# A change to a kernel

A Trainium2 kernel in Tile. Each change is traced through the code before it is run; then its result is given, and at the end why.

## The inputs

From the reference program:

~~~python
D_MODEL = 1024
BATCH = 1
SEQ = 1024
DEPTH = 2
DEC_BATCH = 8
DEC_SEQ = 4
PAST_LEN = 1024
PAGE_SIZE = 128
H_A = 4
DK_A = 32
DV_A = 64
RET_CHUNK = 128
RET_THETA = 10000.0
H_B = 8
KV_B = 2
G_B = H_B // KV_B
HD_B = 64
WINDOW = 128
ROPE_THETA = 500000.0
ROT_B = HD_B // 4
W_C = 256
POOL_WINDOWS = (2, 4, 8, 16)
N_POOL = 4
GC = W_C // N_POOL
POOL_HIST = 15
H_D = 4
DK_D = 64
DV_D = 64
HGRN_CHUNK = 16
W_A = H_A * DV_A
W_B = H_B * HD_B
W_D = H_D * DV_D
N_BRANCH = 4
BRANCH_WIDTHS = (W_A, W_B, W_C, W_D)
W_MIX = W_A + W_B + W_C + W_D
IN_WIDTHS = (
    H_A * DK_A, H_A * DK_A, W_A, W_A,
    H_B * HD_B, KV_B * HD_B, KV_B * HD_B, W_B,
    W_C, W_C,
    H_D * DK_D, H_D * DK_D, W_D, W_D,
    N_BRANCH * D_MODEL,
)
D_IN = sum(IN_WIDTHS)
EPS = 1e-6
kernel_name = "hybrid_gated_parallel_decoder_step"
_drawn_inputs = setup_inputs
def setup_inputs(seed: int = 0) -> dict:
    key = jax.random.key(seed)
    ks = jax.random.split(key, 17)
    def nrm(k, shape, s):
        return jax.random.normal(k, shape, jnp.float32) * s
    return {
        "x_prompt": nrm(ks[0], (BATCH, SEQ, D_MODEL), 1.0),
        "x_sample": nrm(ks[1], (DEC_BATCH, DEC_SEQ, D_MODEL), 1.0),
        "state_ret": nrm(ks[2], (DEPTH, DEC_BATCH, H_A, DK_A, DV_A), 0.5),
        "cache_swa_k": nrm(ks[3], (DEPTH, DEC_BATCH, WINDOW, KV_B, HD_B), 1.0),
        "cache_swa_v": nrm(ks[4], (DEPTH, DEC_BATCH, WINDOW, KV_B, HD_B), 1.0),
        "state_pool": nrm(ks[5], (DEPTH, DEC_BATCH, POOL_HIST, W_C), 1.0),
        "state_hgrn": nrm(ks[6], (DEPTH, DEC_BATCH, H_D, DK_D, DV_D), 0.5),
        "w_in": nrm(ks[7], (DEPTH, D_MODEL, D_IN), D_MODEL ** -0.5),
        "w_branch": nrm(ks[8], (DEPTH, W_MIX, D_MODEL), (W_MIX // N_BRANCH) ** -0.5),
        "w_out": nrm(ks[9], (DEPTH, D_MODEL, D_MODEL), D_MODEL ** -0.5),
        "g_pre": 1.0 + nrm(ks[10], (DEPTH, D_MODEL), 0.1),
        "g_post": 1.0 + nrm(ks[11], (DEPTH, D_MODEL), 0.1),
        "attn_sink": nrm(ks[12], (DEPTH, H_B), 0.5),
        "w_pool": nrm(ks[13], (DEPTH, N_POOL, GC, GC), GC ** -0.5),
        "pool_scale": 1.0 + nrm(ks[14], (DEPTH, W_C), 0.1),
        "g_hgrn": 1.0 + nrm(ks[15], (DEPTH, W_D), 0.1),
        "lower_bounds": nrm(ks[16], (DEPTH, H_D * DK_D), 0.1),
    }
def setup_inputs(seed=0):
    import zlib
    import numpy as np
    out = dict(_drawn_inputs(seed))
    spreads = {}
    factors = {'attn_sink': 8.0}
    for name, (base, spread) in spreads.items():
        noise = np.random.default_rng([zlib.crc32(name.encode()), seed]).standard_normal(out[name].shape)
        drawn = base * np.exp(spread * noise) if base else spread * noise
        out[name] = __import__('jax').numpy.asarray(drawn.astype(out[name].dtype))
    for name, factor in factors.items():
        out[name] = (out[name] * factor).astype(out[name].dtype)
    return out
~~~

## The kernel

This version passes the check below. Parts that the changes do not touch are left out, as marked.

~~~python
import math
from contextlib import ExitStack
import numpy as np
import concourse.bass as bass
import concourse.tile as tile
from concourse import mybir
F32 = mybir.dt.float32
F32R = mybir.dt.float32r
U8 = mybir.dt.uint8
AF = mybir.ActivationFunctionType
ALU = mybir.AluOpType
AX = mybir.AxisListType
DEPTH = 2
DM = 1024
SEQ = 1024
NB = 8
NS = 4
T = SEQ + NB * NS
KT = DM // 128
CH = [(0, 400), (400, 400), (800, 256)]
EPS = 1e-6
NEG = -1e30
RD, RA, RB = 1.0, 0.8, 0.85
T_QD, T_FD, T_ID, T_UC, T_ZC, T_QA, T_KA, T_VA, T_ZD, T_QB, T_KB, T_VB, T_ZA, T_ZB, T_G = (
    0, 2, 4, 6, 8, 10, 11, 12, 14, 16, 20, 21, 22, 24, 28)
CV = (4, 4, 4, 4, 0, 0, 0, 0)
NX, XM = 2, (1, 4)
BR_NK = {"A": 2, "B": 4, "C": 2, "D": 2}
BR_OFF = {"A": 0, "B": 2, "C": 6, "D": 8}
BR_IDX = {"A": 0, "B": 1, "C": 2, "D": 3}
def build(tc, nc, I, O):
    ctx = ExitStack()
    with ctx, tc.manual_schedule(engines={mybir.EngineType.PE}):
        _build(ctx, tc, nc, I, O)
def _build(ctx, tc, nc, I, O):
    cp = ctx.enter_context(tc.tile_pool(name="cp", bufs=1))
    vp = ctx.enter_context(tc.tile_pool(name="vp", bufs=17))
    np_ = ctx.enter_context(tc.tile_pool(name="np", bufs=5))
    wp = ctx.enter_context(tc.tile_pool(name="wp", bufs=10))
    hp = ctx.enter_context(tc.tile_pool(name="hp", bufs=12))
    wt = ctx.enter_context(tc.tile_pool(name="wt", bufs=2))
    sm = ctx.enter_context(tc.tile_pool(name="sm", bufs=14))
    pp = ctx.enter_context(tc.tile_pool(name="pp", bufs=3, space=bass.MemoryType.PSUM))
    pm = ctx.enter_context(tc.tile_pool(name="pm", bufs=5, space=bass.MemoryType.PSUM))
    dr = ctx.enter_context(tc.tile_pool(name="dr", bufs=1, space=bass.MemoryType.DRAM))
    def V(dt=F32, name="v"):
        return vp.tile([128, 2, T], dt, tag="v", name=name)
    def N(n=400, dt=F32, name="n"):
        return np_.tile([128, n], dt, tag="n", name=name)
    def W(shape=(128, 512), dt=F32, name="w"):
        return wp.tile(list(shape), dt, tag="w", name=name)
    def H(shape=(128, 256), dt=F32, name="h"):
        return hp.tile(list(shape), dt, tag="h", name=name)
    def S(n, name="s"):
        return sm.tile([128, n], F32, tag="s", name=name)
    def PP(shape, name="ps"):
        return pp.tile(list(shape), F32, tag="p", name=name)
    def PM(shape, name="pq"):
        return pm.tile(list(shape), F32, tag="m", name=name)
    mm = nc.tensor.matmul
    vec = nc.vector
    act = nc.scalar
    gp = nc.gpsimd
    dma = nc.sync.dma_start
    ident = cp.tile([128, 128], F32, name="ident")
    blk1 = cp.tile([128, 128], F32R, name="blk1")
    blk1f = blk1.bitcast(F32)
    one = cp.tile([128, 128], F32, name="one")
    eps = cp.tile([128, 1], F32, name="eps")
    lvm = cp.tile([128, 4, 64], U8, name="lvm")
    vec.memset(eps, EPS)
    vec.memset(one, 1.0)
    xv = [V(F32, "xv") for _ in range(4)]
    def load_x(c):
        c0, n = CH[c]
        for k in range(4):
            dma(xv[k][:, :, c0:c0 + n], I["x"][:, 2 * k:2 * k + 2, c0:c0 + n])
    load_x(2)
    def load_consts():
        dma(ident, I["ident"])
        lvf = W((128, 256), F32, "lvf")
        dma(lvf, I["lvm"].rearrange("p a b -> p (a b)"))
        vec.tensor_copy(lvm.rearrange("p a b -> p (a b)"), lvf)
        b0 = W((128, 128), F32, "b0")
        dma(b0, I["blk"])
        vec.tensor_copy(blk1, b0)
        dma(lbt, I["lower"])
        for p in range(2):
            mx = S(1, "lbm")
            vec.tensor_reduce(mx, lbt[:, p, :], axis=AX.X, op=ALU.max, negate=True)
            ex = S(DEPTH, "lbe")
            act.activation(ex, lbt[:, p, :], AF.Exp, bias=mx)
            su = S(1, "lbs")
            vec.tensor_reduce(su, ex, axis=AX.X, op=ALU.add)
            vec.reciprocal(su, su)
            vec.tensor_scalar(ex, ex, su, None, op0=ALU.mult)
            for l in range(1, DEPTH):
                vec.tensor_add(ex[:, l:l + 1], ex[:, l:l + 1], ex[:, l - 1:l])
            for l in range(DEPTH):
                vec.tensor_sub(lb[:, l, p:p + 1], ex[:, l:l + 1], ex[:, 0:1])
        vec.tensor_scalar(omlb, lb, -1.0, 1.0, op0=ALU.mult, op1=ALU.add)
        for t_, n_ in ((gpost, "gpost"), (psc, "psc"), (ghg, "ghg"), (sink, "sink"), (sinks, "sinks")):
            dma(t_, I[n_])
        dma(bm, I["bm"])
        yield
    lbt = cp.tile([128, 2, DEPTH], F32, name="lbt")
    lb = cp.tile([128, DEPTH, 2], F32, name="lb")
    omlb = cp.tile([128, DEPTH, 2], F32, name="omlb")
    gpre = cp.tile([128, DEPTH, KT], F32, name="gpre")
    gpost = cp.tile([128, DEPTH, KT], F32, name="gpost")
    psc = cp.tile([128, DEPTH, 2], F32, name="psc")
    ghg = cp.tile([128, DEPTH, 2], F32, name="ghg")
    sink = cp.tile([128, DEPTH, 8], F32, name="sink")
    sinks = cp.tile([128, DEPTH, 2], F32, name="sinks")
    dma(gpre, I["gpre"])
    bm = cp.tile([32, 8], F32, name="bm")
    xmid = dr.tile([128, KT, T], F32, name="xmid")
    oA = dr.tile([128, DEPTH, 2, T], F32, name="oA")
    wend = []
    weights = {}
    wseq, wpos, wnext = [], {}, [0]
    def plan_w(key, src, n):
        wpos[key] = len(wseq)
        wseq.append((key, src, n))
    def load_w(key, src, n):
        if n <= 512:
            raw, hi, lo = W((128, n), F32, "br"), W((128, n), F32R, "bh"), W((128, n), F32R, "bl")
        else:
            raw = wt.tile([128, n], F32, tag="r", name="wr", bufs=1)
            hi = wt.tile([128, n], F32R, tag="h", name="wh", bufs=2)
            lo = wt.tile([128, n], F32R, tag="l", name="wl", bufs=2)
        dma(raw, src)
        act.copy(hi, raw)
        vec.tensor_sub(lo, raw, hi.bitcast(F32))
        weights[key] = (hi.rearrange("p (k m) -> p k m", m=128), lo.rearrange("p (k m) -> p k m", m=128))
    def prefetch(n):
        while wnext[0] < min(n, wend[-1]):
            load_w(*wseq[wnext[0]])
            wnext[0] += 1
    def get_w(key):
        if key in wpos:
            prefetch(wpos[key] + 1)
        return weights.pop(key)
    def load_halves(hi, lo, src):
        for h in range(2):
            sl = slice(512 * h, 512 * h + 512)
            raw = W((128, 512), F32, "wor")
            dma(raw, src[:, sl])
            act.copy(hi[:, sl], raw)
            vec.tensor_sub(lo[:, sl], raw, hi[:, sl].bitcast(F32))
    def load_v(key, src):
        v = V(F32R, "wv").rearrange("p a b -> p (a b)")
        hi, lo = v[:, 0:1024], v[:, 1024:2048]
        load_halves(hi, lo, src)
        weights[key] = [x.rearrange("p (k m) -> p k m", m=128) for x in (hi, lo)]
    def mm3(ps, w, n, hi, lo, nk):
        whi, wlo = w
        for k in range(nk):
            mm(ps, whi[:, k, :], hi(k), start=(k == 0), stop=False)
            mm(ps, whi[:, k, :], lo(k), start=False, stop=False)
            mm(ps, wlo[:, k, :], hi(k), start=False, stop=(k == nk - 1))
    def split(dhi, dlo, src):
        act.copy(dhi, src)
        vec.tensor_sub(dlo, src, dhi.bitcast(F32))
    def rms_rstd(ssum, n):
        ps = PM((128, n), "msps")
        mm(ps, one, ssum, start=True, stop=True)
        act.activation(ssum, ps, AF.Sqrt, bias=eps, scale=1.0 / DM)
        vec.reciprocal(ssum, ssum)
    def norm_stats(n, xk, rs):
        ps = PM((128, n), "msps")
        for k in range(KT):
            sq = W((128, n), F32, "sq")
            act.activation(sq, xk(k), AF.Square)
            mm(ps, one, sq, start=(k == 0), stop=(k == KT - 1))
        yield
        act.activation(rs, ps, AF.Sqrt, bias=eps, scale=1.0 / DM)
        vec.reciprocal(rs, rs)
    def norm_apply(l, c, xk, rs, hT):
        c0, n = CH[c]
        for k in range(KT):
            xs = xk(k)
            (gp if k % 2 else vec).tensor_mul(xs, xs, rs)
            hi = hT[0][k // 2][:, k % 2, c0:c0 + n]
            lo = hT[1][k // 2][:, k % 2, c0:c0 + n]
            g = gpre[:, l, k:k + 1]
            act.activation(hi, xs, AF.Copy, scale=g)
            vec.scalar_tensor_tensor(lo, xs, g, hi.bitcast(F32), op0=ALU.mult, op1=ALU.subtract)
            if k % 2:
                yield
    def new_hT():
        return ([V(F32R, "hhi") for _ in range(4)], [V(F32R, "hlo") for _ in range(4)])
    def pack(n, count, dt, name):
        per = 2 * T // n
        out = []
        while count - len(out) >= per or (count - len(out)) * n > 512:
            t = V(dt, name).rearrange("p a b -> p (a b)")
            out += [t[:, i * n:(i + 1) * n] for i in range(min(per, count - len(out)))]
        while len(out) < count:
            out.append(W((128, n), dt, name))
        return out
    def kview(tiles, c0, n):
        return lambda k: tiles[k // 2][:, k % 2, c0:c0 + n]
    class Layer:
        pass
    def w_in_src(l, t):
        return I["w_in"][l, t]
    def w_br_src(l, i, m):
        o, k = BR_OFF[i], BR_NK[i]
        return I["w_br"][l, m][:, o * 128:(o + k) * 128]
    def swap_rope(raw, dst, tab, mask, n):
        sh = N(n, F32, "ropesh")
        vec.stream_shuffle(sh, raw, mask)
        gp.tensor_mul(sh, sh, tab[:, 1, :])
        vec.tensor_mul(dst, raw, tab[:, 0, :])
        vec.tensor_add(dst, dst, sh)
    MASK_A = [(i + 16) % 32 for i in range(32)]
    MASK_B = [8 + i for i in range(8)] + [i for i in range(8)] + list(range(16, 32))
    def head_norm(src, g):
        prev = None
        items = [(p, c0, n) for p in range(2) for c0, n in CH]
        for it in items + [None]:
            if prev is not None:
                (p, c0, n), sq, (qh, ql) = prev
                v = src[:, p, c0:c0 + n]
                ps = PM((128, n), "hn")
                mm(ps, blk1, qh, start=True, stop=False)
                mm(ps, blk1, ql, start=False, stop=True)
                act.activation(sq, ps, AF.Sqrt, bias=eps, scale=1.0 / 64)
                vec.reciprocal(sq, sq)
                if g is None:
                    vec.tensor_mul(v, v, sq)
                else:
                    vec.scalar_tensor_tensor(v, v, g[p], sq, op0=ALU.mult, op1=ALU.mult)
            if it is not None:
                p, c0, n = it
                sq = W((128, n), F32, "hsq")
                act.activation(sq, src[:, p, c0:c0 + n], AF.Square)
                qh, ql = W((128, n), F32R, "hqh"), W((128, n), F32R, "hql")
                act.copy(qh, sq)
                gp.tensor_sub(ql, sq, qh.bitcast(F32))
                prev = (it, sq, (qh, ql))
            yield
    def mix_D(l, Q, F, VT):
        SBD = H((128, 2, 128), F32, "SBD")
        sc = W((128, 2, 2, 128), F32, "scD")
        Ql = W((128, 4, 2, 64), F32, "Ql")
        for t in [SBD, sc]:
            gp.memset(t, 0.0)
        LV = (4, 8, 16, 32)
        def delta_prep(Qj, Fj, K, nb):
# ... lines 252 to 272 left out
        def delta_mm(prs, nb):
            out = []
            for prh, prl in prs:
                ps = PM((128, nb, 10), "dps")
                psf = ps.rearrange("p n s -> p (n s)")
                mm(psf, blk1, prh, start=True, stop=False)
                mm(psf, blk1, prl, start=False, stop=True)
                out.append(ps)
            return out
        def delta_out(pss, Vj, nb):
            v4 = Vj.rearrange("p a (n f) -> p a n f", f=4)
            tmp = H((128, 2, nb, 4), F32, "dtmp")
            for p, ps in enumerate(pss):
                t6 = H((128, nb, 6), F32, "dt6")
                vec.tensor_mul(tmp[:, p], ps[:, :, 0:4], v4[:, p])
                o = 0
                for d in range(1, 4):
                    vec.tensor_mul(t6[:, :, o:o + 4 - d], ps[:, :, 4 + o:8 + o - d], v4[:, p, :, 0:4 - d])
                    o += 4 - d
                gp.tensor_add(tmp[:, p, :, 1:4], tmp[:, p, :, 1:4], t6[:, :, 0:3])
                gp.tensor_add(tmp[:, p, :, 2:4], tmp[:, p, :, 2:4], t6[:, :, 3:5])
                gp.tensor_add(tmp[:, p, :, 3:4], tmp[:, p, :, 3:4], t6[:, :, 5:6])
            return tmp
        def double(P, Sx, h, n):
            Pv = P.rearrange("p a (n f) -> p (a n) f", f=2 * h)
            Sv = Sx.rearrange("p a (n f) -> p (a n) f", f=2 * h)
            nb = 2 * n // (2 * h)
            vec.tensor_mul(Sv[:, :, 0:h], Sv[:, :, 0:h], Pv[:, :, 2 * h - 1:2 * h].to_broadcast([128, nb, h]))
            vec.tensor_mul(Pv[:, :, h:2 * h], Pv[:, :, h:2 * h], Pv[:, :, h - 1:h].to_broadcast([128, nb, h]))
        class Chunk:
            pass
        def views(s0, n):
            return Q[:, :, s0:s0 + n], F[:, :, s0:s0 + n], VT[:, :, s0:s0 + n]
        def prep1(j):
            c = Chunk()
            c.j = j
            c.Q, c.F, c.V = views(128 * j, 128)
            c.K = H((128, 2, 128), F32, "Kd")
            c.P = H((128, 2, 128), F32, "Pd")
            c.S = H((128, 2, 128), F32, "Sd")
            vec.tensor_scalar(c.K, c.F, -1.0, 1.0, op0=ALU.mult, op1=ALU.add)
            gp.tensor_copy(c.P, c.F)
            gp.memset(c.S, 1.0)
            c.pr = delta_prep(c.Q, c.F, c.K, 32)
            return c
# ... lines 318 to 335 left out
        def scores(c):
            X = [PM((128, 4, 2, 64), f"X{i}") for i in range(2)]
            for li in range(4):
                for p in range(2):
                    for h2 in range(2):
                        sl = slice(64 * h2, 64 * h2 + 64)
                        mm(X[h2][:, li, p, :], c.Kl[li // 2][sl, li % 2, p, :], Ql[sl, li, p, :], start=True, stop=True)
            Y = [PM((128, 2, 64), f"Y{i}") for i in range(2)]
            for p in range(2):
                for h2 in range(2):
                    sl = slice(64 * h2, 64 * h2 + 64)
                    mm(Y[h2][0:64, p, :], c.L[sl, 1, p, :], c.L[sl, 0, p, :], start=True, stop=True)
            for h2 in range(2):
                act.copy(sc[0:64, :, h2, 64:128], Y[h2][0:64])
            for li, h in enumerate(LV):
                mk = lvm[:, li:li + 1, :].to_broadcast([128, 2, 64]).rearrange("p a (n f) -> p a n f", f=h)
                for h2 in range(2):
                    dst = sc[:, :, h2, :].rearrange("p a (n f) -> p a n f", f=2 * h)[:, :, :, h:2 * h]
                    vec.copy_predicated(dst, mk, X[h2][:, li].rearrange("p a (n f) -> p a n f", f=h))
            tp = PM((128, 2, 256), "tpD")
            for p in range(2):
                nc.tensor.transpose(tp[:, 0, p * 128:(p + 1) * 128], c.V[:, p, :], ident)
            for p in range(2):
                nc.tensor.transpose(tp[:, 1, p * 128:(p + 1) * 128], c.S[:, p, :], ident)
            c.vn = H((128, 256), F32, "vnD")
            c.kdn = H((128, 256), F32, "kdnD")
            act.copy(c.vn, tp[:, 0])
            act.copy(c.kdn, tp[:, 1])
        def outs(c):
            j = c.j
# ... lines 366 to 377 left out
            for p in range(2):
                for h2 in range(2):
                    sl = slice(64 * h2, 64 * h2 + 64)
                    if j:
                        vec.scalar_tensor_tensor(SBD[sl, p, sl], SBD[sl, p, sl], c.last[sl, p:p + 1], kvp[sl, p, :],
                                                 op0=ALU.mult, op1=ALU.add)
                    else:
                        vec.tensor_copy(SBD[sl, p, sl], kvp[sl, p, :])
# ... lines 386 to 415 left out
        K = H((128, 2, 32), F32, "Kd")
        P = H((128, 2, 32), F32, "Pd")
        Sx = H((128, 2, 32), F32, "Sd")
        vec.tensor_scalar(K, Fj, -1.0, 1.0, op0=ALU.mult, op1=ALU.add)
        gp.tensor_copy(P, Fj)
        gp.memset(Sx, 1.0)
        prs = delta_prep(Qj, Fj, K, 8)
        double(P, Sx, 1, 32)
        double(P, Sx, 2, 32)
        vec.tensor_mul(Sx, K, Sx)
        Qd = H((128, 2, 2, 32), F32, "Qds")
        gp.memset(Qd, 0.0)
        for h2 in range(2):
            sl = slice(64 * h2, 64 * h2 + 64)
# ... lines 430 to 434 left out
        for p in range(2):
            nc.tensor.transpose(tp[0:32, 0, p * 128:(p + 1) * 128], Vj[:, p, :], ident)
            nc.tensor.transpose(tp[0:32, 1, p * 128:(p + 1) * 128], Sx[:, p, :], ident)
        vk = W((32, 2, 256), F32, "vkD")
        act.copy(vk, tp[0:32])
        ops = PM((64, 2, 8, 2, 4), "opsDs")
        for p in range(2):
# ... lines 442 to 445 left out
        for p in range(2):
# ... lines 447 to 449 left out
            for h2 in range(2):
                a = p * 128 + 64 * h2
                vm = W((32, 8, 64), F32, "vmD")
                vec.tensor_mul(vm, vk[:, 0:1, a:a + 64].to_broadcast([32, 8, 64]),
                               bm.unsqueeze(2).to_broadcast([32, 8, 64]))
                vms.append(vm)
        yield
        for p in range(2):
            kvp = PM((128, 512), "kvDs")
            for h2 in range(2):
                a = p * 128 + 64 * h2
                mm(kvp[64 * h2:64 * h2 + 64, :], vk[:, 1, a:a + 64], vms[2 * p + h2].rearrange("p b e -> p (b e)"),
                   start=True, stop=True)
            pl = P[:, p, :].rearrange("p (b t) -> p b t", t=4)[:, :, 3:4].to_broadcast([128, 8, 64])
            vec.tensor_mul(St[p], St[p], pl)
            vec.tensor_add(St[p], St[p], kvp.rearrange("p (b e) -> p b e", e=64))
# ... lines 466 to 468 left out
    def mix_C(l, U, CX):
# ... lines 470 to 473 left out
        wb = H((128, 2, 128), F32, "wpool")
        gp.memset(wb, 0.0)
        for t in range(2):
            for g in range(2):
# ... lines 478 to 482 left out
        for t in range(2):
            X, Y = CX[:, 0, :], CX[:, 1, :]
# ... lines 485 to 490 left out
            xs, ys = H((128, 8, 20), F32, "xs"), H((128, 8, 20), F32, "ys")
            def dbl(dst, src, sh, sl):
                vec.tensor_add(dst[sl, sh:SEQ], src[sl, sh:SEQ], src[sl, 0:SEQ - sh])
                vec.tensor_copy(dst[sl, 0:sh], src[sl, 0:sh])
            def dbs(dst, src, sh, lo, sl):
                vec.tensor_add(dst[sl, :, lo:20], src[sl, :, lo:20], src[sl, :, lo - sh:20 - sh])
            a, lo_, hi_ = slice(0, 128), slice(0, 64), slice(64, 128)
            dbl(X, u, 1, a)
# ... lines 499 to 510 left out
            yield
            for sl, src, srs in ((lo_, X, xs), (hi_, Y, ys)):
                i16 = W((128, 16), F32, "i16")
                vec.tensor_mul(i16[sl], src[sl, 0:16], inv[sl, t, :])
                vec.tensor_sub(X[sl, 0:16], i16[sl], u[sl, 0:16])
                vec.scalar_tensor_tensor(X[sl, 16:SEQ], src[sl, 16:SEQ], iw[sl, t:t + 1], u[sl, 16:SEQ],
                                         op0=ALU.mult, op1=ALU.subtract)
                vec.scalar_tensor_tensor(X[sl, SEQ:T].rearrange("p (b t) -> p b t", t=4), srs[sl, :, 16:20],
                                         iw[sl, t:t + 1], ex[sl, :, 16:20], op0=ALU.mult, op1=ALU.subtract)
            yield
            for c0, n in CH:
                ps = PM((128, n), "psC")
                mm(ps, wb[:, t, :], X[:, c0:c0 + n], start=True, stop=True)
                act.activation(u[:, c0:c0 + n], ps, AF.Copy, scale=psc[:, l, t:t + 1])
            yield
    def mix_A(l, QK, VT):
# ... lines 527 to 532 left out
        SBD = H((128, 256), F32, "SBDA")
        qb = H((128, 2, 128), F32, "qBD")
        gp.memset(SBD, 0.0)
        gp.memset(qb, 0.0)
        class Chunk:
            pass
        def prep(j):
            c = Chunk()
            c.j, s0 = j, 128 * j
            c.V, c.q, c.k = VT[:, :, s0:s0 + 128], QK[:, 0, s0:s0 + 128], QK[:, 1, s0:s0 + 128]
            for h in range(4):
                sl = slice(32 * h, 32 * h + 32)
                gp.tensor_copy(qb[sl, h % 2, :], c.q[sl])
            c.qd = H((128, 128), F32, "qdA")
            gp.tensor_mul(c.qd, c.q, qk[:, 0, :])
            return c
        def scores(c):
            sps = [PM((128, 2, 128), "spsA") for _ in range(2)]
            for pr in range(2):
                rl = slice(64 * pr, 64 * pr + 64)
                mm(sps[pr].rearrange("p h t -> p (h t)"), c.k[rl], qb[rl].rearrange("p h t -> p (h t)"),
                   start=True, stop=True)
            tps = PM((128, 3, 128), "tpA")
            for p in range(2):
                nc.tensor.transpose(tps[:, p, :], c.V[:, p, :], ident)
            nc.tensor.transpose(tps[:, 2, :], c.k, ident)
            c.Pm = W((128, 4, 128), F32, "PmA")
            for pr in range(2):
                vec.tensor_mul(c.Pm[:, 2 * pr:2 * pr + 2], sps[pr], dm[:, 2 * pr:2 * pr + 2])
            c.vn = H((128, 256), F32, "vnA")
            act.copy(c.vn, tps[:, 0:2, :].rearrange("p a b -> p (a b)"))
            c.kdn = H((128, 128), F32, "kdnA")
            vec.tensor_mul(c.kdn, tps[:, 2, :], qk[:, 1, :])
        def outs(c):
# ... lines 567 to 579 left out
            for h in range(4):
                sl, el = slice(32 * h, 32 * h + 32), slice(64 * h, 64 * h + 64)
                if j:
                    vec.scalar_tensor_tensor(SBD[sl, el], SBD[sl, el], cd[sl, 0:1], kvp[sl, :],
                                             op0=ALU.mult, op1=ALU.add)
                else:
                    vec.tensor_copy(SBD[sl, el], kvp[sl, :])
            act.copy(c.V, ops)
        a = b = None
        for t in range(10):
# ... lines 590 to 608 left out
        qbs = H((128, 4, 32), F32, "qBDs")
        gp.memset(qbs, 0.0)
        for h in range(4):
            sl = slice(32 * h, 32 * h + 32)
            gp.tensor_copy(qbs[sl, h, :], q[sl])
        qd = H((128, 4, 32), F32, "qdAs2")
        gp.tensor_mul(qd, qbs, qds.unsqueeze(1).to_broadcast([128, 4, 32]))
        yield
        sps = PM((32, 4, 32), "spsAs")
        mm(sps.rearrange("p h t -> p (h t)"), k, qbs.rearrange("p h t -> p (h t)"), start=True, stop=True)
        tps = PM((32, 3, 128), "tpAs")
        for p in range(2):
            nc.tensor.transpose(tps[:, p, :], Vj[:, p, :], ident)
        nc.tensor.transpose(tps[:, 2, :], k, ident)
        Pm = H((32, 4, 32), F32, "PmAs")
        vec.tensor_mul(Pm, sps, dms)
        vn = H((32, 256), F32, "vnAs")
        act.copy(vn, tps[:, 0:2, :].rearrange("p a b -> p (a b)"))
        kdn = H((32, 128), F32, "kdnAs")
        vec.tensor_mul(kdn, tps[:, 2, :], kds)
        vms = []
        for h in range(4):
            vm = W((32, 8, 64), F32, "vmA")
            vec.tensor_mul(vm, vn[:, 64 * h:64 * h + 64].unsqueeze(1).to_broadcast([32, 8, 64]),
                           bm.unsqueeze(2).to_broadcast([32, 8, 64]))
            vms.append(vm)
        yield
        opi = PM((128, 2, 32), "opiAs")
        for p in range(2):
            for h2 in range(2):
                h = 2 * p + h2
                mm(opi[64 * h2:64 * h2 + 64, p, :], vn[:, 64 * h:64 * h + 64], Pm[:, h, :], start=True, stop=True)
        act.copy(Vj, opi)
        ops = PM((64, 8, 4, 4), "opsAs")
        for b in range(NB):
            mm(ops[:, b], St[:, b, :], qd[:, :, 4 * b:4 * b + 4], start=True, stop=True)
        for h in range(4):
            v = Vj[64 * (h % 2):64 * (h % 2) + 64, h // 2, :].rearrange("p (b t) -> p b t", t=4)
            vec.tensor_add(v, v, ops[:, :, h, :])
        yield
        kvp = PM((128, 8, 64), "kvAs")
        for h in range(4):
            mm(kvp[32 * h:32 * h + 32].rearrange("p b e -> p (b e)"), kdn[:, 32 * h:32 * h + 32],
               vms[h].rearrange("p b e -> p (b e)"), start=True, stop=True)
        vec.scalar_tensor_tensor(St, St, cd[:, 1:2], kvp, op0=ALU.mult, op1=ALU.add)
        dma(O["ret_s"][l], St)
        yield
        yield from head_norm(VT, None)
        dma(oA[:, l], VT)
    def softmax(ps_list, S_list, mask, sk, rows, nk):
        ng = sum(s.shape[1] for s in S_list)
        mx = S(ng, "mx")
        o = 0
        for ps, s in zip(ps_list, S_list):
            g = s.shape[1]
            vec.tensor_tensor(s, ps, mask.unsqueeze(1).to_broadcast([128, g, nk]), op=ALU.add)
            vec.tensor_reduce(mx[:, o:o + g], s, axis=AX.X, op=ALU.max)
            o += g
        nm = S(ng, "nm")
        vec.tensor_tensor(mx, mx, sk, op=ALU.max)
        vec.tensor_scalar(nm, mx, -1.0, None, op0=ALU.mult)
        es = S(ng, "es")
        vec.tensor_add(es, sk, nm)
        act.activation(es, es, AF.Exp)
        den = S(ng, "den")
        o = 0
        for s in S_list:
            for g in range(s.shape[1]):
                act.activation(s[:, g, :], s[:, g, :], AF.Exp, bias=nm[:, o:o + 1], accum_out=den[:, o:o + 1])
                o += 1
        vec.tensor_add(den, den, es)
        vec.reciprocal(den, den)
        o = 0
        for s in S_list:
            for g in range(s.shape[1]):
                vec.tensor_scalar(s[:, g, :], s[:, g, :], den[:, o:o + 1], None, op0=ALU.mult)
                o += 1
    def mix_B(l, QB, KV):
        msk = H((128, 256), F32, "swam")
        dma(msk, I["swam"])
        dma(O["k_p"][l], KV[:, 0, SEQ - 128:SEQ])
        vts = H((128, 2, 32), F32, "vts")
        vec.tensor_copy(vts, KV[:, :, SEQ:T])
        class Unit:
            pass
        def prep(t):
            u = Unit()
            u.j, u.kv = divmod(t, 2)
            s0 = 128 * u.j
            if u.kv == 0:
                tp = PM((128, 128), "vtpB")
                nc.tensor.transpose(tp, KV[:, 1, s0:s0 + 128], ident)
                act.copy(KV[:, 1, s0:s0 + 128], tp)
            u.k0, u.nk = (s0 - 128, 256) if u.j else (0, 128)
            a = slice(64 * u.kv, 64 * u.kv + 64)
            b = slice(64 - 64 * u.kv, 128 - 64 * u.kv)
            u.Q = []
            for pr in range(2):
                qs = H((128, 2, 128), F32R, "QS")
                src = QB[pr][a, :, s0:s0 + 128]
                act.copy(qs[a], src)
                vec.tensor_sub(qs[b], src, qs[a].bitcast(F32))
                u.Q.append(qs)
            kh, kl = H((128, u.nk), F32R, "KSh"), H((128, u.nk), F32R, "KSl")
            src = KV[a, 0, u.k0:u.k0 + u.nk]
            act.copy(kh[a], src)
            act.copy(kh[b], src)
            vec.tensor_sub(kl[a], src, kh[a].bitcast(F32))
            vec.tensor_sub(kl[b], src, kh[a].bitcast(F32))
            u.K = (kh, kl)
            return u
        def scores(u):
            u.S, pss = [], []
            for pr in range(2):
                ps = PM((128, 2, u.nk), "spsB")
                for g in range(2):
                    mm(ps[:, g, :], u.Q[pr][:, g, :], u.K[0], start=True, stop=False)
                    mm(ps[:, g, :], u.Q[pr][:, g, :], u.K[1], start=False, stop=True)
                pss.append(ps)
                u.S.append(W((128, 2, u.nk), F32, "SB"))
            softmax(pss, u.S, msk[:, 256 - u.nk:256], sink[:, l, 4 * u.kv:4 * u.kv + 4], 128, u.nk)
        def trans(u):
            u.PT = []
            for hf in range(u.nk // 128):
                tp = PM((128, 4, 128), "ptp")
                for g in range(4):
                    nc.tensor.transpose(tp[:, g, :], u.S[g // 2][:, g % 2, hf * 128:hf * 128 + 128], ident)
                PT = W((128, 512), F32, "PT")
                if hf:
                    act.copy(PT, tp.rearrange("p g q -> p (g q)"))
                else:
                    vec.tensor_copy(PT, tp.rearrange("p g q -> p (g q)"))
                u.PT.append(PT)
        def outs(us):
            u = us[0]
            s0 = 128 * u.j
            ops = PM((128, 4, 128), "opsB")
            for hf in range(u.nk // 128):
                for kv in range(2):
                    sl = slice(64 * kv, 64 * kv + 64)
                    mm(ops[sl].rearrange("p g q -> p (g q)"),
                       KV[:, 1, u.k0 + hf * 128:u.k0 + hf * 128 + 128][:, sl], us[kv].PT[hf],
                       start=(hf == 0), stop=(hf == u.nk // 128 - 1))
            act.copy(QB[0][:, :, s0:s0 + 128], ops[:, 0:2, :])
            vec.tensor_copy(QB[1][:, :, s0:s0 + 128], ops[:, 2:4, :])
        us = []
        for t in range(16 + 4):
            if t >= 5 and t % 2:
                outs(us[t - 5:t - 3])
            if 3 <= t < 19:
                trans(us[t - 3])
            if 1 <= t < 17:
                scores(us[t - 1])
            if t < 16:
                us.append(prep(t))
            yield
        dma(O["v_p"][l], KV[:, 1, SEQ - 128:SEQ])
        Ks = KV[:, 0, :].rearrange("p (b w) -> p b w", w=132)
        Vs = KV[:, 1, 0:1024].rearrange("p (b e) -> p b e", e=128)
        dma(Ks[:, :, 0:128], I["kc"][l])
        dma(Vs, I["vc"][l])
        vec.tensor_copy(Ks[:, :, 128:132], vts[:, 0, :].rearrange("p (b t) -> p b t", t=4))
        dma(O["k_s"][l], Ks[:, :, 4:132])
        dma(O["v_s"][l, 0:124], Vs[4:128])
        tp = PM((32, 128), "vsp")
        nc.tensor.transpose(tp, vts[:, 1, :], ident)
        vns = H((32, 128), F32, "vns")
        act.copy(vns, tp)
        dma(O["v_sn"][l], vns)
        mks = H((128, 132), F32, "swas")
        dma(mks, I["swas"])
        bmb = H((128, 2, 8), F32, "bmB")
        dma(bmb, I["bmB"])
        qs = H((128, 4, 4, 8), F32, "qs")
        for pr in range(2):
            vec.tensor_copy(qs[:, :, 2 * pr:2 * pr + 2, :], QB[pr][:, :, SEQ:T].rearrange("p g (c t) -> p c g t", t=8))
        yield
        Ss = []
        for kv in range(2):
            sl = slice(64 * kv, 64 * kv + 64)
            ps = PM((128, 2, 132), "spsBs")
            for b in range(NB):
                r = 32 * (b % 4)
                mm(ps[r:r + 32, b // 4, :], qs[sl, b // 2].rearrange("p g t -> p (g t)"), Ks[sl, b, :],
                   start=True, stop=True)
            Sx = W((128, 2, 132), F32, "SBs")
            sk = sinks[:, l, kv:kv + 1].to_broadcast([128, 2])
            softmax([ps], [Sx], mks, sk, 128, 132)
            pn = H((128, 2, 8, 4), F32, "pn")
            vec.tensor_mul(pn, Sx[:, :, 128:132].unsqueeze(2).to_broadcast([128, 2, 8, 4]),
                           bmb.unsqueeze(3).to_broadcast([128, 2, 8, 4]))
            Ss.append((Sx, pn))
            yield
        yield
        PTs = []
        for Sx, pn in Ss:
            tc_ = PM((128, 2, 128), "ptcs")
            tn = PM((32, 2, 128), "ptns")
            for hf in range(2):
                nc.tensor.transpose(tc_[:, hf, :], Sx[:, hf, 0:128], ident)
                nc.tensor.transpose(tn[:, hf, :], pn[:, hf].rearrange("p b t -> p (b t)"), ident)
            PTc = H((128, 2, 128), F32, "PTc")
            PTn = H((32, 2, 128), F32, "PTn")
            act.copy(PTc, tc_)
            vec.tensor_copy(PTn, tn)
            PTs.append((PTc, PTn))
        yield
        osp = PM((128, 2, 128), "osB")
        for kv in range(2):
            sl = slice(64 * kv, 64 * kv + 64)
            PTc, PTn = PTs[kv]
            for hf in range(2):
                mm(osp[sl, hf, :], vns[:, sl], PTn[:, hf, :], start=True, stop=False)
                for r in range(4):
                    b = 4 * hf + r
                    mm(osp[sl, hf, 32 * r:32 * r + 32], Vs[:, b, sl], PTc[:, hf, 32 * r:32 * r + 32],
                       start=False, stop=(r == 3))
        ov = osp.rearrange("p f (a r g c t) -> p (f a) r g c t", a=2, r=2, g=4, c=2)
        for r2 in range(2):
            for g in range(4):
                dst = QB[g // 2][:, g % 2, SEQ:T].rearrange("p (x r t) -> p x r t", r=2, t=4)
                vec.tensor_copy(dst[:, :, r2, :], ov[:, :, r2, g, r2, :])
        yield
    def list_gen(*gs):
        for g in gs:
            yield from g
    side = []
    phase = [0.0]
    def step():
        while side:
            try:
                next(side[0])
                return
            except StopIteration:
                side.pop(0)
    def pump(rate=1.0):
        phase[0] += rate
        while phase[0] >= 1.0:
            step()
            phase[0] -= 1.0
    def drain(g=None):
        while side and (g is None or g in side):
            step()
    def unit(L, w, consume, c):
        c0, n = CH[c]
        ps = PP((128, n), "pj")
        mm3(ps, w, n, kview(L.hT[0], c0, n), kview(L.hT[1], c0, n), KT)
        consume(ps, c0, n)
    def proj(L, l, t, consume, rate=1):
        w = get_w(("in", l, t))
        prefetch(wpos["in", l, t] + 2)
        for c in range(3):
            unit(L, w, consume, c)
            pump(rate)
    def run(g, n=None):
        k = 0
        for _ in g:
            k += 1
            if k == n:
                return
    def proj_first(L, l, ts, consumes, order, gens):
        ws = [get_w(("in", l, t)) for t in ts]
        for c in order:
            run(gens[c])
            for i, (w, f) in enumerate(zip(ws, consumes)):
                unit(L, w, f, c)
                for g in gens.get((c, i), ()):
                    run(g, 1)
        prefetch(wpos["in", l, T_QD] + 1)
    def z_phase(L, l, i, tbase, o_of, Y, rate):
        nk = BR_NK[i]
        for t in range(nk):
            def cons(ps, c0, n, t=t):
                sg = N(n, F32, "zsg")
                yh, yl = [y[t // 2][:, t % 2, c0:c0 + n] for y in Y]
                if i == "A":
                    act.activation(sg, ps, AF.Tanh, scale=0.5)
                    vec.scalar_tensor_tensor(sg, sg, 1.0, ps, op0=ALU.add, op1=ALU.mult)
                    gp.tensor_mul(sg, sg, o_of(t, c0, n))
                    act.activation(yh, sg, AF.Copy, scale=0.25)
                    vec.scalar_tensor_tensor(yl, sg, 0.25, yh.bitcast(F32), op0=ALU.mult, op1=ALU.subtract)
                else:
                    act.activation(sg, ps, AF.Sigmoid)
                    vec.tensor_mul(sg, ps, sg)
                    gp.tensor_mul(sg, sg, o_of(t, c0, n))
                    split(yh, yl, sg)
            proj(L, l, tbase + t, cons, rate)
    def gates(L, l, i, Y, first, last, rate, hook=None):
        nk = BR_NK[i]
        for m in range(KT):
            if first and m % 2 == 0:
# ... lines 900 to 904 left out
            if hook and m == KT - 2:
                hook()
            if nk == 2:
                w, wb = [x[:, 0:KT] for x in w], [x[:, KT:KT + 2] for x in w]
            else:
                wb = get_w(("br", l, i, m))
                prefetch(wpos["br", l, i, m] + 3)
            for c0, n in CH:
# ... lines 913 to 915 left out
                if i == "A":
                    act.activation(sg, ps, AF.Tanh, scale=0.5)
                else:
                    act.activation(sg, ps, AF.Sigmoid)
                pb = PM((128, n), "gb")
                mm3(pb, wb, n, kview(Y[0], c0, n), kview(Y[1], c0, n), nk)
                a = acc[:, c0:c0 + n]
                if first:
                    vec.tensor_mul(a, pb, sg)
                else:
                    if i == "A":
                        vec.scalar_tensor_tensor(sg, sg, 1.0, pb, op0=ALU.add, op1=ALU.mult)
                    else:
                        vec.tensor_mul(sg, pb, sg)
                    if last:
                        vec.tensor_add(a, a, sg)
                    else:
                        gp.tensor_add(a, a, sg)
                pump(rate)
    def newY(nk):
        h = max(1, nk // 2)
        return ([V(F32R, "yhi") for _ in range(h)], [V(F32R, "ylo") for _ in range(h)])
    def plan(l):
        tiles = lambda t, n: [plan_w(("in", l, t + i), w_in_src(l, t + i), 1024) for i in range(n)]
        def g(i):
            for m in range(KT):
                t = T_G + 8 * BR_IDX[i] + m
                if BR_NK[i] == 2:
                    plan_w(("in", l, t), I["w_g" + i][l, m], 1280)
                else:
                    tiles(t, 1)
                    plan_w(("br", l, i, m), I["w_brB"][l, m], 512)
# ... lines 948 to 961 left out
    XADD = ((0, 1) * 4, (0, 1) * 4, (0, 1) * 4)
    def post(l, c, outs, ssum, stats, xt):
# ... lines 964 to 968 left out
        for m in range(KT):
            vec.scalar_tensor_tensor(outs[m], outs[m], gpost[:, l, m:m + 1], ssum, op0=ALU.mult, op1=ALU.mult)
            (vec if XADD[c][m] else gp).tensor_add(outs[m], outs[m], xt[m])
            dma((O["y"] if last else xmid)[:, m, c0:c0 + n], outs[m])
            if not last:
# ... lines 974 to 984 left out
    def layer(l, hT, order, gens):
        L = Layer()
        L.hT = hT
        L.acc = []
        def c_qd(t):
            def f(ps, c0, n):
                sg = N(n, F32, "qsg")
                act.activation(sg, ps, AF.Sigmoid)
                vec.tensor_mul(Q[:, t, c0:c0 + n], ps, sg)
            return f
        def c_fd(t):
            def f(ps, c0, n):
                sg = N(n, F32, "fsg")
                act.activation(sg, ps, AF.Sigmoid)
                vec.tensor_scalar(F[:, t, c0:c0 + n], sg, omlb[:, l, t:t + 1], lb[:, l, t:t + 1],
                                  op0=ALU.mult, op1=ALU.add)
            return f
        def c_copy(dst):
            def f(ps, c0, n):
                act.copy(dst[:, c0:c0 + n], ps)
            return f
        def c_rope(dst, tab, mask, scale=None):
            def f(ps, c0, n):
                raw = N(n, F32, "roperaw")
                act.activation(raw, ps, AF.Copy, scale=1.0 if scale is None else scale)
                swap_rope(raw, dst[:, c0:c0 + n], tab[:, :, c0:c0 + n], mask, n)
            return f
        def load_oA(t, c0, n):
            o = N(n, F32, "oAl")
            dma(o, oA[:, l, t, c0:c0 + n])
            return o
        U, VD = V(F32, "U"), V(F32, "VD")
        proj_first(L, l, [T_UC, T_UC + 1, T_ID, T_ID + 1][:2 + NX],
                   [c_copy(x[:, t, :]) for x in (U, VD) for t in range(2)][:2 + NX], order, gens)
        CX = V(F32, "CX")
        gC = mix_C(l, U, CX)
        side.append(gC)
        Q, F = V(F32, "Q"), V(F32, "F")
# ... lines 1023 to 1030 left out
        Y = newY(2)
        z_phase(L, l, "C", T_ZC, lambda t, c0, n: U[:, t, c0:c0 + n], Y, RD)
        gates(L, l, "C", Y, True, False, RD)
        tabA = V(F32, "tabA")
        dma(tabA, I["ropeA"])
        QK, VA = V(F32, "QK"), V(F32, "VA")
# ... lines 1037 to 1042 left out
        Y = newY(2)
        z_phase(L, l, "D", T_ZD, lambda t, c0, n: VD[:, t, c0:c0 + n], Y, RA)
        gates(L, l, "D", Y, False, False, RA)
        drain()
        tabB = V(F32, "tabB")
        dma(tabB, I["ropeB"])
        QB, KV = [V(F32, "QB0"), V(F32, "QB1")], V(F32, "KV")
        for g in range(4):
            proj(L, l, T_QB + g, c_rope(QB[g // 2][:, g % 2, :], tabB, MASK_B, scale=0.125))
        proj(L, l, T_KB, c_rope(KV[:, 0, :], tabB, MASK_B))
        proj(L, l, T_VB, c_copy(KV[:, 1, :]))
        side.append(mix_B(l, QB, KV))
        Y = newY(2)
# ... lines 1056 to 1058 left out
        Y = newY(4)
        z_phase(L, l, "B", T_ZB, lambda t, c0, n: QB[t // 2][:, t % 2, c0:c0 + n], Y, 1)
        gates(L, l, "B", Y, False, True, 1, lambda: load_v(("out", l, 0), I["w_out"][l, 0]))
        mT = []
        def conv(c):
            c0, n = CH[c]
            parts = pack(n, 2 * KT, F32R, "mT")
            mT.append((parts[0::2], parts[1::2]))
            for m in range(KT):
                split(parts[2 * m], parts[2 * m + 1], L.acc[m // 2][:, m % 2, c0:c0 + n])
                yield
# ... lines 1070 to 1074 left out
        def app(c):
            yield from norm_apply(l + 1, c, lambda k: allouts[c][k], stats[c], nh)
        ov0 = V(F32, "outv").rearrange("p a b -> p (a b)")
        conv12 = (0 for pair in zip(conv(1), conv(2)) for _ in pair)
        apps = {c: app(c) for c in range(3)}
        xts = []
        for c, (c0, n) in enumerate(CH):
# ... lines 1082 to 1085 left out
            for m in range(KT):
# ... lines 1087 to 1094 left out
                else:
                    om = H((128, n), F32, "om")
                act.copy(om, ps)
                if m == 0:
                    act.activation(ssum, ps, AF.Square)
# ... lines 1100 to 1118 left out
            while len(xt) < KT:
                k = len(xt)
                g = min(2 * T // n, KT - k)
                t = V(F32, "xt").rearrange("p a b -> p (a b)")[:, 0:g * n].rearrange("p (k n) -> p k n", n=n)
                dma(t, xsrc[:, k:k + g, c0:c0 + n])
# ... lines 1124 to 1157 left out
def _constants():
    f = np.float32
    C = {}
# ... lines 1161 to 1163 left out
    pos = np.concatenate([np.arange(SEQ), np.tile(SEQ + np.arange(NS), NB)]).astype(f)
    def rope_tab(theta, half, d_of):
        inv = np.power(f(theta), -np.arange(half, dtype=f) / f(half)).astype(f)
        tab = np.zeros((128, 2, T), f)
        for p in range(128):
            d = d_of(p)
            if d < 2 * half:
                ang = (pos * inv[d % half]).astype(f).astype(np.float64)
                tab[p, 0] = np.cos(ang)
                tab[p, 1] = np.sin(ang) * (-1.0 if d < half else 1.0)
            else:
                tab[p, 0] = 1.0
        return tab
# ... lines 1177 to 1226 left out
    rows = np.concatenate([r(256), 256 + perm_b, 768 + r(512)])
    return cols, rows
def prepare(inp):
    g = {k: np.asarray(v) for k, v in inp.items()}
    A = dict(_constants())
    cols, rows = _columns()
# ... lines 1233 to 1239 left out
    for i, nk in BR_NK.items():
# ... lines 1241 to 1262 left out
OUTS = {
# ... lines 1264 to 1292 left out
def kernel(**inputs):
    import concourse.bacc as _bacc
    from concourse.bass_utils import run_bass_kernel_spmd as _run
    nc = _bacc.Bacc("TRN2", target_bir_lowering=False, num_devices=1)
    arrays = prepare(inputs)
    I = {k: nc.dram_tensor("in_" + k, v.shape, mybir.dt.from_np(v.dtype), kind="ExternalInput").ap()
         for k, v in arrays.items()}
    O = {k: nc.dram_tensor("out_" + k, s, F32, kind="ExternalOutput").ap() for k, s in OUTS.items()}
    with tile.TileContext(nc) as tc:
        build(tc, nc, I, O)
    r = _run(nc, [{"in_" + k: v for k, v in arrays.items()}], core_ids=[0])
    return finish({k: np.asarray(r.results[0]["out_" + k]) for k in OUTS})
~~~

## The check

Each version is built for the chip and then run in the instruction-level simulator with its race detector on. The run must end, and the outputs must be finite and agree with the reference within bounds. A version can fail by a data race, a semaphore race, a deadlock, NaN or inf, wrong values, a read of memory that it has not written, or a refusal by the build. The simulator fills memory that was never written with NaN and refuses most reads of bytes that still belong to an earlier tile. Tile gives a tile its slot at its first write; tiles of one tag take their slots in the order in which the code first writes them, while other ready work may be reordered; a deadlock over slots is found when the kernel is built.

## Change 1, to the kernel above

~~~diff
--- before.py
+++ after.py
@@ -102,6 +102,8 @@
         for t_, n_ in ((gpost, "gpost"), (psc, "psc"), (ghg, "ghg"), (sink, "sink"), (sinks, "sinks")):
             dma(t_, I[n_])
         dma(bm, I["bm"])
+        vec.tensor_scalar(nsink, sink, -1.0, None, op0=ALU.mult)
+        vec.tensor_scalar(nsinks, sinks, -1.0, None, op0=ALU.mult)
         yield
     lbt = cp.tile([128, 2, DEPTH], F32, name="lbt")
     lb = cp.tile([128, DEPTH, 2], F32, name="lb")
@@ -112,6 +114,8 @@
     ghg = cp.tile([128, DEPTH, 2], F32, name="ghg")
     sink = cp.tile([128, DEPTH, 8], F32, name="sink")
     sinks = cp.tile([128, DEPTH, 2], F32, name="sinks")
+    nsink = cp.tile([128, DEPTH, 8], F32, name="nsink")
+    nsinks = cp.tile([128, DEPTH, 2], F32, name="nsinks")
     dma(gpre, I["gpre"])
     bm = cp.tile([32, 8], F32, name="bm")
     xmid = dr.tile([128, KT, T], F32, name="xmid")
@@ -655,18 +659,16 @@
         yield
         yield from head_norm(VT, None)
         dma(oA[:, l], VT)
-    def softmax(ps_list, S_list, mask, sk, rows, nk):
+    def softmax(ps_list, S_list, mask, sk, nsk, nk):
         ng = sum(s.shape[1] for s in S_list)
-        mx = S(ng, "mx")
+        nm = S(ng, "nm")
         o = 0
         for ps, s in zip(ps_list, S_list):
             g = s.shape[1]
-            vec.tensor_tensor(s, ps, mask.unsqueeze(1).to_broadcast([128, g, nk]), op=ALU.add)
-            vec.tensor_reduce(mx[:, o:o + g], s, axis=AX.X, op=ALU.max)
-            o += g
-        nm = S(ng, "nm")
-        vec.tensor_tensor(mx, mx, sk, op=ALU.max)
-        vec.tensor_scalar(nm, mx, -1.0, None, op0=ALU.mult)
+            for i in range(g):
+                vec.tensor_tensor_reduce(s[:, i, :], ps[:, i, :], mask, -1.0, nsk(o), op0=ALU.add, op1=ALU.min,
+                                         accum_out=nm[:, o:o + 1])
+                o += 1
         es = S(ng, "es")
         vec.tensor_add(es, sk, nm)
         act.activation(es, es, AF.Exp)
@@ -674,7 +676,7 @@
         o = 0
         for s in S_list:
             for g in range(s.shape[1]):
-                act.activation(s[:, g, :], s[:, g, :], AF.Exp, bias=nm[:, o:o + 1], accum_out=den[:, o:o + 1])
+                act.activation(s[:, g, :], s[:, g, :], AF.Exp, bias=nm[:, o:o + 1], scale=-1.0, accum_out=den[:, o:o + 1])
                 o += 1
         vec.tensor_add(den, den, es)
         vec.reciprocal(den, den)
@@ -707,14 +709,14 @@
                 qs = H((128, 2, 128), F32R, "QS")
                 src = QB[pr][a, :, s0:s0 + 128]
                 act.copy(qs[a], src)
-                vec.tensor_sub(qs[b], src, qs[a].bitcast(F32))
+                gp.tensor_sub(qs[b], src, qs[a].bitcast(F32))
                 u.Q.append(qs)
             kh, kl = H((128, u.nk), F32R, "KSh"), H((128, u.nk), F32R, "KSl")
             src = KV[a, 0, u.k0:u.k0 + u.nk]
             act.copy(kh[a], src)
-            act.copy(kh[b], src)
             vec.tensor_sub(kl[a], src, kh[a].bitcast(F32))
-            vec.tensor_sub(kl[b], src, kh[a].bitcast(F32))
+            dma(kh[b].bitcast(F32), kh[a].bitcast(F32))
+            dma(kl[b].bitcast(F32), kl[a].bitcast(F32))
             u.K = (kh, kl)
             return u
         def scores(u):
@@ -726,7 +728,8 @@
                     mm(ps[:, g, :], u.Q[pr][:, g, :], u.K[1], start=False, stop=True)
                 pss.append(ps)
                 u.S.append(W((128, 2, u.nk), F32, "SB"))
-            softmax(pss, u.S, msk[:, 256 - u.nk:256], sink[:, l, 4 * u.kv:4 * u.kv + 4], 128, u.nk)
+            softmax(pss, u.S, msk[:, 256 - u.nk:256], sink[:, l, 4 * u.kv:4 * u.kv + 4],
+                    lambda o: nsink[:, l, 4 * u.kv + o:4 * u.kv + o + 1], u.nk)
         def trans(u):
             u.PT = []
             for hf in range(u.nk // 128):
@@ -793,7 +796,7 @@
                    start=True, stop=True)
             Sx = W((128, 2, 132), F32, "SBs")
             sk = sinks[:, l, kv:kv + 1].to_broadcast([128, 2])
-            softmax([ps], [Sx], mks, sk, 128, 132)
+            softmax([ps], [Sx], mks, sk, lambda o: nsinks[:, l, kv:kv + 1], 132)
             pn = H((128, 2, 8, 4), F32, "pn")
             vec.tensor_mul(pn, Sx[:, :, 128:132].unsqueeze(2).to_broadcast([128, 2, 8, 4]),
                            bmb.unsqueeze(3).to_broadcast([128, 2, 8, 4]))
~~~

### Trace

1. The hunks, in order.
 - `load_consts`: two `vec.tensor_scalar` negations, `sink` to `nsink` and `sinks` to `nsinks`.
 - Constants: tiles `nsink` [128, 2, 8] and `nsinks` [128, 2, 2] in `cp`.
 - `softmax` signature: `rows` is dropped and `nsk`, a function of `o`, is added.
 - `softmax` first loop: add, max-reduce, max with sink and negation become one `tensor_tensor_reduce` per group; tag "s" loses `mx`.
 - `softmax` Exp: gains `scale=-1.0`.
 - `prep` of `mix_B`: low half of `qs` moves from VectorE to GpSimd.
 - `prep`: `kh[b]` and `kl[b]` are filled by sync-queue DMA from the `a` halves.
 - Two call sites of `softmax` pass negated sinks.

2. New constants. The closure names `nsink` and `nsinks` are bound beside `sink`, whose own binding also stands after the `def`. `load_consts` is a generator, so its body runs only when advanced. The printed body issues `dma(t_, I[n_])` for both sinks, then the negations, before its single `yield`. Any advance that fills `sink` also fills `nsink`. The place that advances it is left out, but `sink` has the same first need in `mix_B`. Growth is 64 + 16 bytes of data per partition before padding, which is small. Every element is written: both layers, 8 and 2 columns. Closed by the two added lines themselves.

3. Arithmetic of the fused op. Operands: `s[:, i, :]`, `ps[:, i, :]`, `mask`, -1.0, `nsk(o)`, add, min, accumulator `nm[:, o:o+1]`. Read as element = (ps + mask) * -1.0, folded by min from the seed, the stored score is -(x) and nm = min(-sink, min(-x)) = -max(sink, max x). The old code produced the same nm by `mx`, the max with `sk`, then times -1.0. A masked column holds about +1e30 in s, and min ignores it while any real score or the finite sink seed exists. Seed and fold agree, since both are negated.

4. Exp. ACTIVATE computes func(scale * in + bias), as the Trainium skill's ScalarE page states. With scale -1.0 and in = -x the argument is x + nm = x - max. A masked column gives -1e30 + nm, hence 0. `es = sk + nm` is sink - max, still the positive `sk`. Does any other reader of s between the reduce and Exp expect the positive sign? The only reader is the Exp, which overwrites s in place; the `den` scaling comes after. Closed by `act.activation(s[:, g, :], s[:, g, :], AF.Exp, ... scale=-1.0, ...)`.

5. Group indices. Prompt: two score tiles with g = 2, so o = 0, 1 in the first and 2, 3 in the second. `nsink[:, l, 4*kv + o]` for kv = 1, o = 3 is column 7, the last of 8. The matching `sk` slice is columns 4..7. nm has ng = 4 columns, each written once. Decode: one tile, g = 2, o = 0, 1; both use `nsinks[:, l, kv:kv+1]`, just as `sk` broadcasts it. The lambdas read `u` and `kv` during the call, so late binding changes nothing.

6. Shapes and memories. `ps[:, i, :]` is [128, nk] in PSUM with nk = 128, 256 or 132; the mask is [128, nk] in SBUF: `msk[:, 256 - u.nk:256]` gives 128 columns at j = 0 and 256 later, and `mks` is [128, 132]. VectorE has one tensor input from PSUM here, the permitted count. Output, seed and accumulator are in SBUF from partition 0 in fp32. Is an address legal as the seed? The Trainium skill allows a [P, 1] scalar operand on VectorE in general; it does not describe this op's argument order. No printed line contradicts the use, but some risk remains.

7. Are all PSUM bytes written in decode? b = 0..7 gives r = 0, 32, 64, 96 for column 0 and again for column 1, each 32 rows by 132 columns, so all 128 x 2 x 132 are covered. The prompt matmuls fill all 128 rows for g = 0, 1, nk columns each.

8. Tag "s", 14 slots. First-write order was mx, nm, es, den and is now nm, es, den. `nm` is first written by the accumulator output, before `es`. Fewer live tiles ask for no new slot.

9. GpSimd subtraction. For kv = 0, a = 0..63 and b = 64..127; for kv = 1 the reverse. Both inputs, `src` and `qs[a]`, are SBUF and start on the same partition; neither is PSUM. The output starts 64 partitions away. Can a Q7 core write outside its native 16? The Trainium skill's GPSIMD page says each core works on its native 16 partitions for `tensor_tensor`, and does not settle separate input and output starts. Other printed GpSimd ops keep input and output on one range, so this is a new form. The starts are quadrant-aligned and 64 rows match 64 rows. It stays a modest risk, not a demonstrated fault. The F32R output on GpSimd also appears in `head_norm` (`gp.tensor_sub(ql, ...)`).

10. Ordering of `qs`. ScalarE writes `qs[a]`, GpSimd reads it and writes `qs[b]`, TensorE reads both in `scores`. These are three different engines on tracked tile accesses, so Tile supplies the waits. The first write of the tile is still `act.copy(qs[a], src)`, so slot order in tag "h" is unchanged.

11. The K DMAs. `kh[a]` is written by ScalarE, `kl[a]` by VectorE, then each DMA copies 64 partitions by nk fp32 words. Values: the old `kh[b]` was the same rounding of the same `src`, and the old `kl[b]` the same difference, so the copied bits are equal. With F32 on both sides no cast is asked of HWDGE; without the bitcast an F32R destination would cast, which the DMA page reserves for SWDGE. The partition step sits in dim 0, and source and destination are disjoint halves. Descriptors: 64 rows of at most 1 KiB, far below any limit.

12. Is anything stale in the K halves? The matmuls read `u.K[0]` and `u.K[1]` over 128 rows; the DMA writes are earlier accesses of the same tile, and Tile orders the matmul after their completion. Slot release also depends on them. First writes are `kh[a]` then `kl[a]`, the same order as before. A cycle would need the DMA to wait on a later PE instruction, yet for its data each copy waits only for its one producer, `act.copy` or `vec.tensor_sub`, which takes the tile's slot as before.

13. F32R provenance: the matmul now takes an operand half-written through an F32 view. The bits are copies of F32R-rounded words, so numerically nothing changes. Whether the builder insists on a rounding producer for each F32R operand is not shown; elsewhere F32R tiles are written by compute engines. This is the third open risk.

14. Weighing. No ordering, index, coverage or sign fault was found. The riskiest new accesses are the DMA into `kh[b]`, closed for dtype and value by the double `bitcast(F32)` of rounded data, and the fused reduction, closed by `nsk(o)` matching the min fold. The residual doubt is a build refusal over the F32 writer of an F32R operand or over the new op's form. The forecast is a pass.

Verdict before the run: it passes the check (chance of passing: 71 in 100).

### Result

The version passed the check. It also gave the right result on a Trainium2 chip.

## Why change 1 passed

A near version was refused by the build:

~~~text
ValueError: only gpsimd can initiate dmas that cast (dtypes that differ, or float32r to float32r), but attempted to cast in_=AP(tensor=Tile(name='KSh_6183', shape=VecI64([128, 128]), dtype=dt.float32r, base_partition=0, manual_sbuf_range=None, manual_base_name=None, donated_from=None), offset=0, ap=[[128, 64], [1, 128]], const_val=None, runtime_checks=(), dep_tracking_offset=None) to out=AP(tensor=Tile(name='KSh_6183', shape=VecI64([128, 128]), dtype=dt.float32r, base_partition=0, manual_sbuf_range=None, manual_base_name=None, donated_from=None), offset=8192, ap=[[128, 64], [1, 128]], const_val=None, runtime_checks=(), dep_tracking_offset=None)
  line 850, in pump: step()
[cut]
~~~

From that version to this one:

~~~diff
--- before.py
+++ after.py
@@ -716,6 +716,6 @@
             act.copy(kh[a], src)
             vec.tensor_sub(kl[a], src, kh[a].bitcast(F32))
-            dma(kh[b], kh[a])
-            dma(kl[b], kl[a])
+            dma(kh[b].bitcast(F32), kh[a].bitcast(F32))
+            dma(kl[b].bitcast(F32), kl[a].bitcast(F32))
             u.K = (kh, kl)
             return u
~~~

The place where this could most easily have broken is the new copy of the K halves in `prep`. `kh` and `kl` are F32R tiles, and `dma` is `nc.sync.dma_start`. The near version issued `dma(kh[b], kh[a])`; the build refused it with "only gpsimd can initiate dmas that cast (dtypes that differ, or float32r to float32r)". The message names one tile, `KSh_6183`, as both source and destination, with 64 partitions of 128 elements and offset 8192, which is partition 64 of a 128-element row. So equal dtypes do not help: the message states the rule, and the Trainium skill's DMA page gives the reason, that a float32r source is read as float32, so a float32r destination always casts. The line that keeps this version right is `dma(kh[b].bitcast(F32), kh[a].bitcast(F32))`, with its twin for `kl`: both sides are float32, so the sync queue moves bits unchanged. Those bits were already written as F32R by `act.copy(kh[a], src)` and `vec.tensor_sub(kl[a], src, kh[a].bitcast(F32))`.

The fused reduction holds because `-1.0`, `op1=ALU.min` and `nsk(o)` carry the same sign, and `scale=-1.0` undoes it in the Exp.

The trace in hindsight. The forecast was right. Step 11 decided it: "without the bitcast an F32R destination would cast", which the near version's message confirms. Step 8 holds: the tiles of tag "s" in one `softmax` call drop from four to three, as printed. Steps 6, 9 and 13 left doubts on the seed operand of `tensor_tensor_reduce`, on GpSimd reading one 64-partition half and writing the other, and on an F32R matmul operand half-filled through an F32 view. The build, the simulator and the chip run accept all three here. Step 2 rested partly on the left-out line that advances `load_consts`.

To carry over. When a change copies a float32r tile by DMA from the sync queue, check that both sides are viewed as float32; float32r to float32r counts as a cast and the build refuses it there.
